# A change to a kernel

A Trainium2 kernel in raw Bass. Each change is traced through the code before it is run; then its result is given, and at the end why.

## The inputs

From the reference program:

~~~python
D_MODEL = 1024
BATCH = 1
SEQ = 256
DEPTH = 2
DEC_BATCH = 8
DEC_SEQ = 8
PAST_LEN = 256
PAGE_SIZE = 128
MIX_WIDTH = D_MODEL
N_MIXERS = 4
GROUP_WIDTH = MIX_WIDTH // N_MIXERS
HEAD_DIM = 64
ATT_HEADS = GROUP_WIDTH // HEAD_DIM
MOBA_BLOCK = 256
MOBA_TOP_K = 3
QUERY_BLOCK = 128
POOL_WINDOWS = (2, 4, 8, 16)
POOL_GROUP = GROUP_WIDTH // len(POOL_WINDOWS)
POOL_HIST = max(POOL_WINDOWS) - 1
CONV_WIDTH = 31
CONV_HIST = CONV_WIDTH - 1
GMLP_CHUNK = 128
GMLP_HEADS = 4
GMLP_HEAD_DIM = GROUP_WIDTH // GMLP_HEADS
IN_COLS = 3 * GROUP_WIDTH + GROUP_WIDTH + 2 * GROUP_WIDTH + 2 * GROUP_WIDTH
FFN_DIM = ((8 * D_MODEL // 3 + 127) // 128) * 128
RMS_EPS = 1e-6
LN_EPS = 1e-5
kernel_name = 'hymba_moba_pool_conv_gmlp_step'
~~~

The reference program's inputs, by name, type and shape:

~~~text
x_prompt: float32 [1, 256, 1024]
x_sample: float32 [8, 8, 1024]
cache_k: float32 [2, 20, 128, 4, 64]
cache_v: float32 [2, 20, 128, 4, 64]
state_pool: float32 [2, 8, 15, 256]
state_conv: float32 [2, 8, 30, 256]
page_table: int32 [8, 2]
ffn1_norm: float32 [2, 1024]
ffn1_w_gate: float32 [2, 1024, 2816]
ffn1_w_up: float32 [2, 1024, 2816]
ffn1_w_down: float32 [2, 2816, 1024]
mix_norm: float32 [2, 1024]
w_in: float32 [2, 1024, 2048]
q_norm: float32 [2, 64]
k_norm: float32 [2, 64]
pool_w: float32 [2, 4, 64, 64]
pool_scale: float32 [2, 256]
conv_w: float32 [2, 31, 256]
conv_b: float32 [2, 256]
conv_ln_g: float32 [2, 256]
conv_ln_b: float32 [2, 256]
conv_pw: float32 [2, 256, 256]
gate_norm: float32 [2, 256]
spatial_w: float32 [2, 4, 128, 128]
spatial_b: float32 [2, 4, 128]
w_out: float32 [2, 1024, 1024]
ffn2_norm: float32 [2, 1024]
ffn2_w_gate: float32 [2, 1024, 2816]
ffn2_w_up: float32 [2, 1024, 2816]
ffn2_w_down: float32 [2, 2816, 1024]
~~~

## The kernel

This version passes the check below. Parts that the changes do not touch are left out, as marked.

~~~python
from contextlib import ExitStack
import concourse.bass as bass
from concourse import mybir
F32 = mybir.dt.float32
F32R = mybir.dt.float32r
I32 = mybir.dt.int32
ALU = mybir.AluOpType
ACT = mybir.ActivationFunctionType
AX = mybir.AxisListType
P = 128
DEPTH, D_MODEL, FFN = 2, 1024, 2816
SEQ, DEC_B, DEC_T = 256, 8, 8
NS = DEC_B * DEC_T
TOK = SEQ + NS
PAST, PAGE = 256, 128
PAGES = PAST // PAGE
HEADS, HEAD = 4, 64
KEYS = PAST + DEC_T
POOL_HIST, CONV_W, CONV_HIST = 15, 31, 30
RMS_EPS, LN_EPS = 1e-6, 1e-5
SCALE = HEAD ** -0.5
DT = D_MODEL // P
FT = FFN // P
GT = 2
IT_G, IT_D, IT_I, IT_O = FT // 2, DT, 4, 2
BASE_G1 = 0
BASE_D1 = BASE_G1 + IT_G
BASE_I = BASE_D1 + IT_D
BASE_O = BASE_I + IT_I
# ... lines 30 to 35 left out
HALVES8 = ((0, 8), (0, 8), (8, 8), (8, 8))
# ... lines 37 to 39 left out
T_I = T_D1 + DT
# ... lines 41 to 44 left out
V_QG, V_KG, V_PS, V_CB, V_LG, V_LB, V_GG, V_CW = 0, 1, 2, 4, 6, 8, 10, 12
NV = V_CW + CONV_W * GT
# ... lines 47 to 53 left out
    def __init__(self, sem, per_layer, head=0):
        self.sem, self.per, self.head = sem, per_layer, head
    def at(self, layer, k):
        return layer * self.per + (k + self.head)
def hybrid_decoder(nc, xT, w8, w11, gains, vecs, consts, pool_w, conv_pw, sp_wT, sp_b,
# ... lines 59 to 61 left out
    with ctx:
# ... lines 63 to 94 left out
        vec = sb("vec", [P, DEPTH * NV])
# ... lines 96 to 102 left out
        conv_in = sb("conv_in", [P, GT, CONV_HIST + SEQ + DEC_B * (CONV_HIST + DEC_T)])
        pool_in = sb("pool_in", [P, GT, POOL_HIST + SEQ + DEC_B * (POOL_HIST + DEC_T)])
        conv_y = sb("conv_y", [P, GT, TOK])
# ... lines 106 to 112 left out
        prob = sb("prob", [P, HEADS, 3 * P])
# ... lines 114 to 117 left out
        z_v = sb("z_v", [P, GT, TOK], at=ffn_region)
        z_u = sb("z_u", [P, GT, TOK], at=ffn_region)
        z_w = sb("z_w", [P, GT, TOK], at=ffn_region)
        v_tok = sb("v_tok", [P, 2, GT * P], at=ffn_region)
        v_tok_s = sb("v_tok_s", [NS, GT * P], at=ffn_region)
        w_tok = sb("w_tok", [P, 2, GT * P], at=ffn_region)
        w_tok_s = sb("w_tok_s", [NS, GT * P], at=ffn_region)
        prob_t = sb("prob_t", [P, HEADS, 3 * P], at=norm_region)
# ... lines 126 to 134 left out
        pool_m = tmp[:, 6:8, :]
# ... lines 136 to 144 left out
        at, views = 0, {}
# ... lines 146 to 148 left out
        ident = views["ident"]
        bank = [ctx.enter_context(nc.psum_tensor(f"bank{i}", [P, 512], F32)) for i in range(8)]
        def sig(name, per_layer, head=0):
            return Signal(ctx.enter_context(nc.semaphore(name)), per_layer, head)
# ... lines 153 to 164 left out
        taken = sig("taken", TILES, 4)
# ... lines 166 to 175 left out
        h_ok = sig("h_ok", 2 * FT)
        h_hi_ok = sig("h_hi_ok", 2 * FT)
        h_lo_ok = sig("h_lo_ok", 2 * FT)
        zeros_ok = sig("zeros_ok", 0)
# ... lines 180 to 186 stand in the diff
        qk_inv = sig("qk_inv", 1)
        qk_rep = sig("qk_rep", 4)
        qk_ok = sig("qk_ok", 4)
        pads = sig("pads", 6)
        sp_ok = sig("sp_ok", 4)
        sp_rep = sig("sp_rep", 1)
        v_tr = sig("v_tr", 2)
        v_copied = sig("v_copied", 2)
# ... lines 195 to 199 left out
        p_tr = sig("p_tr", 4)
        p_copied = sig("p_copied", 4)
# ... lines 202 to 204 left out
        s_biased = sig("s_biased", 2)
# ... lines 206 to 215 left out
        gelu_ok = sig("gelu_ok", 4)
        gm_sq_ok = sig("gm_sq_ok", 2)
        gm_sum = sig("gm_sum", 1)
        gm_rt = sig("gm_rt", 1)
        gm_v = sig("gm_v", 3)
        gm_tr = sig("gm_tr", 2)
        gm_copied = sig("gm_copied", 2)
        gm_mm = sig("gm_mm", 2)
        gm_ok = sig("gm_ok", 2)
# ... lines 225 to 228 left out
        cv_mean = sig("cv_mean", 1)
        cv_cent = sig("cv_cent", 2)
        cv_sq = sig("cv_sq", 2)
        cv_var = sig("cv_var", 1)
        cv_rt = sig("cv_rt", 1)
        cv_ln = sig("cv_ln", 3)
        cv_act = sig("cv_act", 2)
# ... lines 236 to 241 stand in the diff
            rows = ap2d[:, hist + SEQ:hist + SEQ + DEC_B * width].rearrange("p (b t) -> p b t", b=DEC_B)
            return prompt, rows
        def batch(ap2d):
            return ap2d.rearrange("p (b t) -> p b t", b=DEC_B)
        def hold(engine, sem, value):
            engine.wait_ge(sem, value)
            engine.sem_inc(passed.sem, 1)
        block = ctx.enter_context(nc.Block())
        @block.sync
        def _(sp):
# ... lines 252 to 255 left out
            def load_slot(L, base, i, j, weights, row, halves):
                sp.wait_ge(split.sem, L * split.per + (base + i) * 4 + j + 1)
                first, count = halves[j]
                src = weights[bass.ds(row, 1), j % 2, :, first * P:(first + count) * P].rearrange("a p n -> (a p) n")
# ... lines 260 to 263 left out
            def load_small(L):
                hold(sp, states_out.sem, states_out.at(L, 0))
# ... lines 266 to 286 left out
            def store_states(L):
                layer = bass.ds(L, 1)
                sp.wait_ge(mix_ok.sem, mix_ok.at(L, mix_ok.per))
                sp.dma_start(kT[layer, :, :, :].rearrange("l c p t -> p (l c) t"), qk[:, 1:4:2, :]).then_inc(states_out.sem, 16)
                sp.dma_start(vT[layer, :, :, :].rearrange("l c p t -> p (l c) t"), z_v[:, :, :]).then_inc(states_out.sem, 16)
                sp.dma_start(poolT[layer, :, :, :].rearrange("l c p t -> p (l c) t"), pool_in[:, :, SEQ:SEQ + POOL_HIST]).then_inc(states_out.sem, 16)
                sp.dma_start(convT[layer, :, :, :].rearrange("l c p t -> p (l c) t"), conv_in[:, :, SEQ:SEQ + CONV_HIST]).then_inc(states_out.sem, 16)
                sp.dma_start(gateT[layer, :, :, :].rearrange("l c p t -> p (l c) t"), z_w[:, :, SEQ:TOK]).then_inc(states_out.sem, 16)
                for c in range(GT):
                    _, rows = split_tokens(pool_in[:, c, :], POOL_HIST + DEC_T, POOL_HIST)
                    sp.dma_start(pool_sT[layer, c, :, :, :].rearrange("l p b t -> (l p) b t"), rows[:, :, DEC_T:]).then_inc(states_out.sem, 16)
                    _, rows = split_tokens(conv_in[:, c, :], CONV_HIST + DEC_T, CONV_HIST)
                    for half in range(2):
                        sp.dma_start(conv_sT[layer, c, :, 4 * half:4 * half + 4, :].rearrange("l p b t -> (l p) b t"),
                                     rows[:, 4 * half:4 * half + 4, DEC_T:]).then_inc(states_out.sem, 16)
            load(0, BASE_G1, 0, w8, W8_G1, HALVES8)
            with sp.Fori(0, DEPTH) as L:
# ... lines 304 to 310 left out
                hold(sp, slots.sem, slots.at(L, 4 * BASE_I))
# ... lines 312 to 319 left out
                with sp.Fori(0, IT_G) as i:
                    load(L, BASE_G2, i, w8, L * W8_ROWS + W8_G2 + i, HALVES8)
                with sp.Fori(0, IT_D) as i:
                    load(L, BASE_D2, i, w11, L * W11_ROWS + IT_D + i, HALVES11)
                load(L + 1, BASE_G1, 0, w8, L * W8_ROWS + (W8_ROWS + W8_G1), HALVES8)
# ... lines 325 to 331 left out
        def _(pool):
            pool.sem_inc(split.sem, 4)
            def split_iteration(L, base, i, halves):
                for j in range(4):
                    count = halves[j][1]
# ... lines 337 to 342 stand in the diff
                pool.wait_ge(small_in.sem, small_in.at(L, 16 * SMALLS))
                steps = [0]
                def done(ins):
                    ins.then_inc(pool_step.sem, 1)
                    steps[0] += 1
                    hold(pool, pool_step.sem, pool_step.at(L, steps[0]))
                def add(dst, src, lanes, c, shift, lead):
                    done(pool.tensor_tensor(dst[lanes, c, lead:width], src[lanes, c, lead:width],
                                            src[lanes, c, lead - shift:width - shift], ALU.add))
                low, high, every = slice(0, 64), slice(64, P), slice(0, P)
                add(win1, pool_in, every, 0, 1, 1)
                add(win1, pool_in, every, 1, 1, 1)
                add(win2, pool_in, low, 0, 1, 1)
                add(win2, win1, high, 0, 2, 3)
                add(win2, win1, every, 1, 2, 3)
                add(win1, win2, every, 1, 4, 7)
                add(win2, win1, high, 1, 8, 15)
                done(pool.tensor_copy(win2[low, 1, 15:width], win1[low, 1, 15:width]))
                hold(pool, qk_ok.sem, qk_ok.at(L, 4))
# ... lines 362 to 368 left out
                done(pool.tensor_tensor(pool_m[:, :, 0:POOL_HIST + 1], win2[:, :, POOL_HIST:2 * POOL_HIST + 1], first, ALU.mult))
                done(pool.tensor_tensor(pool_m[:, :, 0:SEQ], pool_m[:, :, 0:SEQ],
                                        pool_in[:, :, POOL_HIST:POOL_HIST + SEQ], ALU.subtract))
                for c in range(GT):
                    _, rows = split_tokens(pool_in[:, c, :], POOL_HIST + DEC_T, POOL_HIST)
                    last = pool.tensor_tensor(batch(pool_m[:, c, SEQ:TOK]), batch(pool_m[:, c, SEQ:TOK]),
                                              rows[:, :, POOL_HIST:], ALU.subtract)
                last.then_inc(pool_step.sem, 1)
                assert steps[0] + 1 == pool_step.per
            pool.wait_ge(x_in[1].sem, 16)
            for d in range(DT // 2, DT):
                pool.tensor_tensor(tmp[:, d, :], x[:, d, :], x[:, d, :], ALU.mult).then_inc(squared_too.sem, 1)
            split_iteration(0, BASE_G1, 0, HALVES8)
            with pool.Fori(0, DEPTH) as L:
                with pool.Fori(1, IT_G) as i:
                    split_iteration(L, BASE_G1, i, HALVES8)
                with pool.Fori(0, IT_D) as i:
# ... lines 386 to 391 stand in the diff
                with pool.Fori(0, IT_G) as i:
                    split_iteration(L, BASE_G2, i, HALVES8)
                with pool.Fori(0, IT_D) as i:
                    split_iteration(L, BASE_D2, i, HALVES11)
                split_iteration(L + 1, BASE_G1, 0, HALVES8)
        @block.tensor
        def _(pe):
            pe.sem_inc(slots.sem, 4)
            def use_slot(L, base, i, j, out, k_tiles, in_hi, in_lo, first, last, before_k=None):
                pe.wait_ge(split.sem, L * split.per + (base + i) * 4 + (j + 1 + split.head))
                for n, k in enumerate(k_tiles):
# ... lines 403 to 408 left out
                    mm = pe.matmul(out, lo, in_hi[:, k, :], start=False, stop=last and end)
                mm.then_inc(slots.sem, 1)
            def bank_free(L, tile):
                pe.wait_ge(taken.sem, L * taken.per + tile + 1)
            def sum_squares(L, n):
                pe.wait_ge(consts_in.sem, 48)
                pe.wait_ge(summed.sem, L * summed.per + (n + 1) * (DT + 1))
                pe.matmul(bank[6][:, 0:TOK], views["ones"], sumsq[:, :], start=True, stop=True).then_inc(norm_sum.sem, 1)
            def column(L, base, tile0, norm, i, j, first=False):
                bank_free(L, i * 4 + (tile0 + j))
                ready = (lambda n, k: pe.wait_ge(xg_lo_ok.sem, L * xg_lo_ok.per + norm * DT + k + 1)) if first and j == 0 else None
# ... lines 420 to 425 left out
            def down(L, base, tile0, ffn):
                with pe.Fori(0, IT_D // 2) as i2:
                    for e in range(2):
                        i = i2 * 2 + e
                        pe.wait_ge(taken.sem, L * taken.per + i + (tile0 - 2 + 1 + 4))
# ... lines 431 to 437 left out
            def qk_sums(L):
                pe.wait_ge(qk_sq.sem, qk_sq.at(L, 4))
                hsum = views["hsum"].rearrange("p (t n) -> p t n", t=4)
                for t in range(4):
                    mm = pe.matmul(bank[4][0:8, 0:TOK], hsum[:, t, :], qk_square[:, t, :], start=t == 0, stop=t == 3)
                mm.then_inc(qk_sum.sem, 1)
# ... lines 444 to 448 left out
            def prompt_scores(L):
                pe.wait_ge(qk_ok.sem, qk_ok.at(L, 4))
                for h in range(HEADS):
                    c, lanes = h // 2, slice(64 * (h % 2), 64 * (h % 2) + 64)
                    for t in range(2):
                        mm = pe.matmul(bank[4 + h][:, t * P:t * P + (t + 1) * P], qk[lanes, 2 * c, t * P:(t + 1) * P],
                                       qk[lanes, 2 * c + 1, 0:(t + 1) * P], start=True, stop=True)
                    mm.then_inc(p_scores.sem, 1)
            def value_rows(L):
# ... lines 458 to 464 stand in the diff
                          w_sp[0:8, :, 0:DEC_T], start=True, stop=True).then_inc(sp_rep.sem, 1)
                for c in range(GT):
                    mm = pe.transpose(bank[1][0:NS, c * P:(c + 1) * P], z_v[:, c, SEQ:TOK], ident)
                mm.then_inc(v_tr.sem, 1)
            def batch_scores(L):
                pe.wait_ge(pads.sem, pads.at(L, 6))
                pe.wait_ge(kv_in.sem, kv_in.at(L, kv_in.per))
                for g in range(2):
                    pe.wait_ge(p_biased.sem, p_biased.at(L, g + 1))
                    for b4 in range(4):
                        b = 4 * g + b4
                        for c in range(GT):
                            mm = pe.matmul(bank[4 + g][32 * b4:32 * b4 + 32, 0:KEYS], q_pad[:, c, b, :], k_all[:, c, b, :],
                                           start=c == 0, stop=c == 1)
                    mm.then_inc(s_scores.sem, 1)
            def gate_square_sum(L):
                pe.wait_ge(gm_sq_ok.sem, gm_sq_ok.at(L, 2))
                pe.wait_ge(p_biased.sem, p_biased.at(L, 3))
                for c in range(GT):
                    mm = pe.matmul(bank[6][:, 0:TOK], views["ones"], gm_sq[:, c, :], start=c == 0, stop=c == 1)
# ... lines 485 to 491 stand in the diff
                mm.then_inc(cv_mean.sem, 1)
            def conv_variance(L):
                pe.wait_ge(cv_sq.sem, cv_sq.at(L, 2))
                for c in range(GT):
                    mm = pe.matmul(bank[7][:, 0:TOK], views["ones"], conv_sq[:, c, :], start=c == 0, stop=c == 1)
# ... lines 497 to 516 stand in the diff
                pe.wait_ge(v_copied.sem, v_copied.at(L, 1))
                for c in range(GT):
                    for h2 in range(2):
                        h, lanes = 2 * c + h2, slice(64 * h2, 64 * h2 + 64)
                        for t in range(2):
                            for kt in range(t + 1):
                                mm = pe.matmul(bank[4 + c][lanes, t * P:(t + 1) * P], v_tok[:, kt, h * 64:(h + 1) * 64],
                                               prob_t[:, h, (t + kt) * P:(t + kt + 1) * P], start=kt == 0, stop=kt == t)
                    mm.then_inc(p_att.sem, 1)
            def spatial_gates(L):
                pe.wait_ge(sp_ok.sem, sp_ok.at(L, 4))
                pe.wait_ge(v_copied.sem, v_copied.at(L, 2))
                pe.wait_ge(gm_copied.sem, gm_copied.at(L, 2))
                sel = views["gsel"].rearrange("p (c n) -> p c n", c=GT)
                for c in range(GT):
                    pe.matmul(bank[c][:, 0:TOK], sel[0:HEADS, c, :], bias_sp[:, :], start=True, stop=False, skip_group_check=True)
                    for h2 in range(2):
# ... lines 534 to 536 left out
                                      start=False, stop=False, skip_group_check=True)
                        mm = pe.matmul(bank[c][lanes, SEQ:TOK], w_tok_s[:, g * 64:(g + 1) * 64],
                                       w_sps[:, g, :, :].rearrange("p b t -> p (b t)"),
                                       start=False, stop=h2 == 1, skip_group_check=True)
# ... lines 541 to 546 stand in the diff
                    pe.transpose(bank[6 + g][0:NS, PAST:PAST + P], prob_new[:, g, :, :].rearrange("p b t -> p (b t)"),
                                 ident).then_inc(s_tr.sem, 1)
            def batch_attention(L):
                for g in range(2):
                    pe.wait_ge(s_copied.sem, s_copied.at(L, 2 * g + 2))
                    pe.matmul(bank[2 + g][:, 0:GT * P], prob_nt[:, g, :], v_tok_s[:, :], start=True, stop=False, skip_group_check=True)
                    for b4 in range(4):
                        for n in range(PAGES):
                            mm = pe.matmul(bank[2 + g][32 * b4:32 * b4 + 32, 0:GT * P],
# ... lines 556 to 558 left out
                    mm.then_inc(s_out.sem, 1)
            def batch_attention_transposes(L):
                pe.wait_ge(s_out_ok.sem, s_out_ok.at(L, 2))
                for c in range(GT):
                    for g in range(2):
                        mm = pe.transpose(bank[6][:, (2 * c + g) * P:(2 * c + g + 1) * P], out_s[:, g, c * P:(c + 1) * P], ident)
                mm.then_inc(s_out_tr.sem, 1)
            def pool_map(L):
                pe.wait_ge(s_out_ok.sem, s_out_ok.at(L, 2))
                pe.wait_ge(pool_step.sem, pool_step.at(L, pool_step.per))
                for c in range(GT):
                    pe.matmul(bank[(7, 3)[c]][:, 0:TOK], w_pool[:, c, :], pool_m[:, c, :], start=True, stop=True).then_inc(pool_mm.sem, 1)
            def conv_map(L):
                pe.wait_ge(mix_ok.sem, mix_ok.at(L, 2))
                pe.wait_ge(cv_act.sem, cv_act.at(L, 2))
                for m in range(GT):
                    for c in range(GT):
                        mm = pe.matmul(bank[4 + m][:, 0:TOK], w_pw[:, c, m * P:(m + 1) * P], conv_y[:, c, :], start=c == 0, stop=c == 1)
                    mm.then_inc(cv_pw.sem, 1)
            with pe.Fori(0, DEPTH) as L:
                gate_up(L, BASE_G1, T_G1, 0)
                down(L, BASE_D1, T_D1, 0)
                columns(L, BASE_I, T_I, 1, 0, first=True)
                columns(L, BASE_I, T_I, 1, 1)
                pe.wait_ge(small_in.sem, small_in.at(L, small_in.per))
                column(L, BASE_I, T_I, 1, 2, 0)
                column(L, BASE_I, T_I, 1, 2, 1)
                qk_sums(L)
                column(L, BASE_I, T_I, 1, 2, 2)
                column(L, BASE_I, T_I, 1, 2, 3)
                qk_spread(L)
                column(L, BASE_I, T_I, 1, 3, 0)
                prompt_scores(L)
                column(L, BASE_I, T_I, 1, 3, 1)
                batch_scores(L)
                gate_square_sum(L)
# ... lines 595 to 603 stand in the diff
                spatial_gates(L)
                batch_attention(L)
                pool_map(L)
                conv_map(L)
                batch_attention_transposes(L)
                with pe.Fori(0, IT_O) as i:
                    for j in range(4):
# ... lines 611 to 613 left out
                        use_slot(L, BASE_O, i, j, bank[j][:, 0:TOK], [k for k, _ in MIX_ORDER], mix_hi, mix_lo, True, True, ready)
# ... lines 615 to 617 left out
        def _(act):
# ... lines 619 to 622 left out
            def round_input(gain_col, d):
                act.activation(xg_hi[:, bass.ds(d, 1), :].rearrange("p a t -> p (a t)"), x[:, bass.ds(d, 1), :].rearrange("p a t -> p (a t)"),
                               ACT.Identity, scale=gain[:, bass.ds(gain_col, 1)]).then_inc(xg_hi_ok.sem, 1)
            def norm_input(gain_col, d, e, sum_count):
                round_input(gain_col, d)
                hold(act, summed.sem, sum_count)
                act.activation(square[:, e, :], x[:, bass.ds(d, 1), :].rearrange("p a t -> p (a t)"), ACT.Square).then_inc(squared.sem, 1)
            def round_slot(L, base, i, j, halves):
                count = halves[j][1]
                act.wait_ge(raw_in[j].sem, L * raw_in[j].per + (base + i) * 16 + 16)
                act.wait_ge(slots.sem, L * slots.per + (base + i) * 4 + j + 1)
                act.activation(w_hi[:, j, 0:count * P], raw[:, j, 0:count * P], ACT.Copy).then_inc(split_hi.sem, 1)
            def silu(L, i, m, tile0):
                act.wait_ge(taken.sem, L * taken.per + i * 4 + (tile0 + 2 * m + 1 + taken.head))
                act.activation(tmp[:, 2 + m, :], tmp[:, m, :], ACT.Silu).then_inc(silu_ok.sem, 1)
            def round_h(L, i, m, ffn):
                hold(act, h_ok.sem, L * h_ok.per + i * 2 + (ffn * FT + m + 1))
                act.activation(h_hi[:, bass.ds(i * 2 + m, 1), :].rearrange("p a t -> p (a t)"), tmp[:, 6 + m, :],
                               ACT.Copy).then_inc(h_hi_ok.sem, 1)
# ... lines 642 to 684 left out
            with act.Fori(0, DEPTH) as L:
# ... lines 686 to 689 left out
                def sigmoid(c):
                    act.wait_ge(taken.sem, taken.at(L, T_I + 2 * c + 2))
# ... lines 692 to 698 left out
                for t in range(4):
                    round_slot(L, BASE_I, 2, t, HALVES8)
                    act.wait_ge(taken.sem, taken.at(L, T_I + 4 + t + 1))
# ... lines 702 to 708 left out
                def gelu(z, tile):
                    act.wait_ge(taken.sem, taken.at(L, tile + 1))
                    act.activation(z, z, ACT.Gelu_apprx_tanh).then_inc(gelu_ok.sem, 1)
                for c in range(GT):
                    gelu(z_w[:, c, :], T_I + 9 + 2 * c)
                for c in range(GT):
                    act.wait_ge(gelu_ok.sem, gelu_ok.at(L, c + 1))
                    act.activation(gm_sq[:, c, :], z_w[:, c, :], ACT.Square).then_inc(gm_sq_ok.sem, 1)
                round_slot(L, BASE_O, 0, 0, HALVES8)
                gelu(z_u[:, 0, :], T_I + 12)
                act.wait_ge(p_max.sem, p_max.at(L, 3))
                for t in range(2):
                    for h in range(HEADS):
                        cols = slice(t * P, t * P + (t + 1) * P)
                        act.activation(prob[:, h, cols], prob[:, h, cols], ACT.Exp, bias=stat[:, 8 + 4 * t + h:9 + 4 * t + h],
                                       scale=SCALE, accum_out=stat[:, 16 + 4 * t + h:17 + 4 * t + h]).then_inc(p_exp.sem, 1)
                round_slot(L, BASE_O, 0, 1, HALVES8)
                act.wait_ge(s_max.sem, s_max.at(L, 2))
                for g in range(2):
                    act.activation(prob_s[:, g, :], prob_s[:, g, :], ACT.Exp, bias=stat[:, 34 + g:35 + g], scale=SCALE,
                                   accum_out=stat[:, 36 + g:37 + g]).then_inc(s_exp.sem, 1)
# ... lines 730 to 753 stand in the diff
                for g in range(2):
# ... lines 755 to 760 stand in the diff
                                   bias=vec[:, bass.ds(L * NV + (V_LB + c), 1)]).then_inc(cv_act.sem, 1)
                for c in range(GT):
                    act.wait_ge(gm_ok.sem, gm_ok.at(L, c + 1))
                    act.activation(mix_hi[:, 6 + c, :], gated[:, c, :], ACT.Copy).then_inc(gm_hi.sem, 1)
                for g in range(2):
                    act.wait_ge(s_out.sem, s_out.at(L, g + 1))
                    act.activation(out_s[:, g, :], bank[2 + g][:, 0:GT * P], ACT.Copy).then_inc(s_out_ok.sem, 1)
                for c in range(GT):
                    hold(act, pool_mm.sem, pool_mm.at(L, c + 1))
                    act.activation(mix_hi[:, 2 + c, :], bank[(7, 3)[c]][:, 0:TOK], ACT.Identity,
                                   scale=vec[:, bass.ds(L * NV + (V_PS + c), 1)]).then_inc(pool_hi.sem, 1)
                for c in range(GT):
                    act.wait_ge(cv_pw.sem, cv_pw.at(L, c + 1))
                    act.activation(mix_hi[:, 4 + c, :], bank[4 + c][:, 0:TOK], ACT.Copy).then_inc(cv_hi.sem, 1)
                act.wait_ge(s_att.sem, s_att.at(L, 4))
                act.activation(mix_hi[:, 0:2, SEQ:TOK], att_s[:, :, :], ACT.Copy).then_inc(s_att_hi.sem, 1)
# ... lines 777 to 782 left out
                hold(act, states_out.sem, states_out.at(L, states_out.per))
# ... lines 784 to 786 left out
        def _(dve):
# ... lines 788 to 796 left out
            def input_rest(gain_col, d, tile_count):
                one = x[:, bass.ds(d, 1), :].rearrange("p a t -> p (a t)")
                dve.wait_ge(xg_hi_ok.sem, tile_count + 1)
                dve.scalar_tensor_tensor(out=xg_lo[:, bass.ds(d, 1), :].rearrange("p a t -> p (a t)"), in0=one,
                                         scalar=gain[:, bass.ds(gain_col, 1)],
                                         in1=xg_hi[:, bass.ds(d, 1), :].bitcast(F32).rearrange("p a t -> p (a t)"),
                                         op0=ALU.mult, op1=ALU.subtract).then_inc(xg_lo_ok.sem, 1)
            def add_square(squares, signal, tile_count, sum_count):
                dve.wait_ge(signal.sem, tile_count + 1)
                dve.wait_ge(summed.sem, sum_count + 1)
                dve.tensor_tensor(sumsq[:, :], sumsq[:, :], squares, ALU.add).then_inc(summed.sem, 1)
# ... lines 808 to 831 left out
            def residual(L, base, tile0, norm, factor, tiles_an_iteration, banks):
                n_banks = len(banks)
                with dve.Fori(0, DT // n_banks) as i:
                    for e in range(n_banks):
# ... lines 836 to 839 left out
                        dve.scalar_tensor_tensor(out=one, in0=bank[banks[e]][:, 0:TOK], scalar=factor, in1=one,
                                                 op0=ALU.mult, op1=ALU.add).then_inc(taken.sem, 1)
# ... lines 842 to 845 left out
            for d in range(DT // 2):
                dve.tensor_tensor(tmp[:, d, :], x[:, d, :], x[:, d, :], ALU.mult).then_inc(squared_first.sem, 1)
# ... lines 848 to 850 left out
            def take(L, t, dst, b=None):
                dve.wait_ge(slots.sem, slots.at(L, 4 * BASE_I + t + 1))
                dve.tensor_tensor(dst, bank[t % 4][:, 0:TOK], rms[:, :], ALU.mult).then_inc(taken.sem, 1)
            def history(c):
                return split_tokens(conv_in[:, c, :], CONV_HIST + DEC_T, CONV_HIST)[1]
            def prompt_tap(L, k, c):
                dve.wait_ge(taps.sem, L * taps.per + k * GT + (c - 1))
                dve.scalar_tensor_tensor(out=conv_y[:, c, 0:SEQ], in0=conv_in[:, c, bass.ds(k, SEQ)],
                                         scalar=vec[:, bass.ds(L * NV + k * GT + (V_CW + c), 1)],
                                         in1=conv_y[:, c, 0:SEQ], op0=ALU.mult, op1=ALU.add).then_inc(taps.sem, 1)
            def prompt_taps(L, k0, k1):
                if k0 == 0:
                    for c in range(GT):
                        dve.wait_ge(glu_ok.sem, glu_ok.at(L, 2 * c + 1))
                        dve.tensor_scalar(conv_y[:, c, 0:SEQ], conv_in[:, c, 0:SEQ], vec[:, bass.ds(L * NV + (V_CW + c), 1)],
                                          vec[:, bass.ds(L * NV + (V_CB + c), 1)], ALU.mult, ALU.add).then_inc(taps.sem, 1)
                    k0 = 1
                assert (k1 - k0) % 5 == 0
                with dve.Fori(0, (k1 - k0) // 5) as i:
                    for u in range(5):
                        for c in range(GT):
                            prompt_tap(L, i * 5 + (k0 + u), c)
            def history_tap(L, k, c):
                y = batch(conv_y[:, c, SEQ:TOK])
                weight = vec[:, bass.ds(L * NV + k * GT + (V_CW + c), 1)]
                window = history(c)[:, :, bass.ds(k, DEC_T)]
                if isinstance(k, int) and k == 0:
                    dve.tensor_scalar(y, window, weight, vec[:, bass.ds(L * NV + (V_CB + c), 1)], ALU.mult, ALU.add).then_inc(batch_taps.sem, 1)
                else:
                    dve.wait_ge(batch_taps.sem, L * batch_taps.per + k * GT + (c - 1))
                    dve.scalar_tensor_tensor(out=y, in0=window, scalar=weight, in1=y, op0=ALU.mult, op1=ALU.add).then_inc(batch_taps.sem, 1)
            def gate_up_and_history(L, base, tile0, ffn):
                gate_up_step(L, base, tile0, ffn, 0)
                dve.wait_ge(small_in.sem, small_in.at(L, small_in.per))
                for c in range(GT):
                    history_tap(L, 0, c)
                with dve.Fori(1, IT_G) as i:
                    gate_up_step(L, base, tile0, ffn, i)
# ... lines 889 to 894 stand in the diff
                dve.tensor_tensor(w_sp[:, :, :], w_sp[:, :, :], views["tril"].rearrange("p (g t) -> p g t", g=1).to_broadcast([P, HEADS, P]),
                                  ALU.mult).then_inc(sp_ok.sem, 1)
                dve.tensor_copy(bias_sp[:, 0:SEQ].rearrange("p (n t) -> p n t", n=2),
                                b_sp[:, :].rearrange("p (n t) -> p n t", n=1).to_broadcast([HEADS, 2, P])).then_inc(sp_ok.sem, 1)
                dve.tensor_copy(batch(bias_sp[:, SEQ:TOK]),
                                b_sp[:, 0:DEC_T].rearrange("p (n t) -> p n t", n=1).to_broadcast([HEADS, DEC_B, DEC_T])).then_inc(sp_ok.sem, 1)
                residual(L, BASE_D1, T_D1, 1, 0.5, 1, (4, 5))
                invert_norm(L, 1)
                for c in range(GT):
                    take(L, 2 * c, z_a[:, c, :])
                    take(L, 2 * c + 1, z_g[:, c, :])
                for c in range(GT):
                    dve.wait_ge(glu_sig.sem, glu_sig.at(L, c + 1))
                    dve.tensor_tensor(conv_in[:, c, CONV_HIST:CONV_HIST + SEQ], z_a[:, c, 0:SEQ], z_g[:, c, 0:SEQ], ALU.mult).then_inc(glu_ok.sem, 1)
                    dve.tensor_tensor(history(c)[:, :, CONV_HIST:], batch(z_a[:, c, SEQ:TOK]), batch(z_g[:, c, SEQ:TOK]), ALU.mult).then_inc(glu_ok.sem, 1)
                def take_pool(c):
                    dve.wait_ge(slots.sem, slots.at(L, 4 * BASE_I + 8 + 2 * c + 1))
                    dve.tensor_tensor(pool_in[:, c, POOL_HIST:POOL_HIST + SEQ], bank[2 * c][:, 0:SEQ], rms[:, 0:SEQ], ALU.mult)
                    _, rows = split_tokens(pool_in[:, c, :], POOL_HIST + DEC_T, POOL_HIST)
                    dve.tensor_tensor(rows[:, :, POOL_HIST:], batch(bank[2 * c][:, SEQ:TOK]), batch(rms[:, SEQ:TOK]), ALU.mult).then_inc(taken.sem, 1)
# ... lines 915 to 927 left out
                for t in range(4):
                    dve.wait_ge(qk_rep.sem, qk_rep.at(L, t + 1))
                    dve.scalar_tensor_tensor(out=qk[:, t, :], in0=qk[:, t, :], scalar=vec[:, bass.ds(L * NV + (V_QG, V_KG)[t % 2], 1)],
                                             in1=bank[4 + t][:, 0:TOK], op0=ALU.mult, op1=ALU.mult).then_inc(qk_ok.sem, 1)
                dve.wait_ge(qk_ok.sem, qk_ok.at(L, 4))
                for c in range(GT):
                    for h2 in range(2):
                        lanes, h = slice(64 * h2, 64 * h2 + 64), 2 * c + h2
                        dve.tensor_copy(q_pad[lanes, c, :, h * DEC_T:(h + 1) * DEC_T], batch(qk[lanes, 2 * c, SEQ:TOK])).then_inc(pads.sem, 1)
                    dve.tensor_copy(k_all[:, c, :, PAST:KEYS], batch(qk[:, 2 * c + 1, SEQ:TOK])).then_inc(pads.sem, 1)
                prompt_taps(L, 21, 26)
                take(L, 12, z_u[:, 0, :])
                for h in range(HEADS):
                    dve.wait_ge(p_scores.sem, p_scores.at(L, h + 1))
                    dve.scalar_tensor_tensor(out=prob[:, h, :], in0=views["dist"], scalar=2.0 ** (-8.0 * (h + 1) / HEADS) / SCALE,
                                             in1=bank[4 + h][:, 0:3 * P], op0=ALU.mult, op1=ALU.add).then_inc(p_biased.sem, 1)
                dve.wait_ge(p_biased.sem, p_biased.at(L, 4))
                dve.tensor_reduce(stat[:, 0:4], prob[:, :, 0:P], AX.X, ALU.max).then_inc(p_max.sem, 1)
                dve.tensor_reduce(stat[:, 4:8], prob[:, :, P:3 * P], AX.X, ALU.max).then_inc(p_max.sem, 1)
# ... lines 947 to 959 stand in the diff
                dve.wait_ge(s_biased.sem, s_biased.at(L, 2))
                dve.tensor_reduce(stat[:, 32:34], prob_s[:, :, :], AX.X, ALU.max).then_inc(s_max.sem, 1)
                dve.wait_ge(s_max.sem, s_max.at(L, 1))
                dve.tensor_scalar(stat[:, 34:36], stat[:, 32:34], -SCALE, None, ALU.mult).then_inc(s_max.sem, 1)
                dve.wait_ge(p_exp.sem, p_exp.at(L, 8))
                dve.reciprocal(stat[:, 24:32], stat[:, 16:24]).then_inc(p_norm.sem, 1)
                dve.wait_ge(p_norm.sem, p_norm.at(L, 1))
                for t in range(2):
                    cols, n = slice(t * P, t * P + (t + 1) * P), (t + 1) * P
# ... lines 969 to 976 stand in the diff
                                             in1=gm_root[:, :], op0=ALU.mult, op1=ALU.mult).then_inc(gm_v.sem, 1)
                dve.wait_ge(s_exp.sem, s_exp.at(L, 2))
                dve.reciprocal(stat[:, 38:40], stat[:, 36:38]).then_inc(s_norm.sem, 1)
# ... lines 980 to 990 stand in the diff
                                  views["newm"].rearrange("p (g b t) -> p g b t", g=2, b=DEC_B), ALU.mult).then_inc(s_norm.sem, 1)
                dve.wait_ge(cv_rt.sem, cv_rt.at(L, 1))
                dve.reciprocal(conv_root[:, :], conv_root[:, :]).then_inc(cv_ln.sem, 1)
                dve.wait_ge(cv_ln.sem, cv_ln.at(L, 1))
                for c in range(GT):
                    dve.tensor_tensor(conv_y[:, c, :], conv_y[:, c, :], conv_root[:, :], ALU.mult).then_inc(cv_ln.sem, 1)
                dve.wait_ge(sp_rep.sem, sp_rep.at(L, 1))
                dve.wait_ge(v_copied.sem, v_copied.at(L, 2))
                dve.tensor_tensor(w_sps[:, :, :, :],
                                  bank[1][0:NS, 256:288].rearrange("p (g b t) -> p g b t", g=HEADS, b=1).to_broadcast([NS, HEADS, DEC_B, DEC_T]),
                                  views["bmask"][0:NS, :].rearrange("p (g b t) -> p g b t", g=1, b=DEC_B).to_broadcast([NS, HEADS, DEC_B, DEC_T]),
                                  ALU.mult).then_inc(sp_ok.sem, 1)
                def low_part(c, out_lo, src, out_hi):
                    dve.tensor_tensor(out_lo, src, out_hi.bitcast(F32), ALU.subtract).then_inc(mix_ok.sem, 1)
# ... lines 1005 to 1010 stand in the diff
                for c in range(GT):
                    dve.wait_ge(gm_hi.sem, gm_hi.at(L, c + 1))
                    low_part(c, mix_lo[:, 6 + c, :], gated[:, c, :], mix_hi[:, 6 + c, :])
                for c in range(GT):
                    dve.wait_ge(pool_hi.sem, pool_hi.at(L, c + 1))
                    dve.scalar_tensor_tensor(out=mix_lo[:, 2 + c, :], in0=bank[(7, 3)[c]][:, 0:TOK],
                                             scalar=vec[:, bass.ds(L * NV + (V_PS + c), 1)], in1=mix_hi[:, 2 + c, :].bitcast(F32),
                                             op0=ALU.mult, op1=ALU.subtract).then_inc(mix_ok.sem, 1)
# ... lines 1019 to 1022 left out
                for c in range(GT):
                    for h2 in range(2):
                        lanes, h = slice(64 * h2, 64 * h2 + 64), 2 * c + h2
                        src = bank[6][lanes, 2 * c * P:2 * (c + 1) * P].rearrange("p (b n) -> p b n", b=DEC_B)[:, :, h * DEC_T:(h + 1) * DEC_T]
# ... lines 1027 to 1031 left out
                hold(dve, states_out.sem, states_out.at(L, states_out.per))
# ... lines 1033 to 1071 left out
def kernel(**inputs):
# ... lines 1073 to 1145 left out
    def rows(t):
# ... lines 1147 to 1157 left out
~~~

## The check

Each version is built for the chip and then run in the instruction-level simulator with its race detector on. The run must end, and the outputs must be finite and agree with the reference within bounds. A version can fail by a data race, a semaphore race, a deadlock, NaN or inf, wrong values, a read of memory that it has not written, or a refusal by the build. The simulator fills memory that was never written with NaN and refuses most reads of bytes that still belong to an earlier tile.

## Change 1, to the kernel above

~~~diff
--- before.py
+++ after.py
@@ -180,7 +180,8 @@
         glu_sig = sig("glu_sig", 2)
         glu_ok = sig("glu_ok", 4)
         taps = sig("taps", 2 * CONV_W)
-        batch_taps = sig("batch_taps", 2 * CONV_W)
+        batch_taps = sig("batch_taps", 2 * (CONV_HIST - DEC_T + 1))
+        late_taps = sig("late_taps", 2 * DEC_T)
         qk_sq = sig("qk_sq", 4)
         qk_sum = sig("qk_sum", 1)
         qk_rt = sig("qk_rt", 1)
@@ -236,6 +237,7 @@
         cv_pw = sig("cv_pw", 2)
         cv_hi = sig("cv_hi", 2)
         mix_ok = sig("mix_ok", 9)
+        P_TR_BANK = (4, 5, 6, 0)
         MIX_ORDER = ((6, 3), (7, 4), (2, 5), (3, 6), (4, 7), (5, 8), (0, 9), (1, 9))
         def split_tokens(ap2d, width, hist):
             prompt = ap2d[:, 0:hist + SEQ]
@@ -337,6 +339,22 @@
                     pool.wait_ge(split_hi.sem, L * split_hi.per + (base + i) * 4 + j + 1)
                     pool.tensor_tensor(w_lo[:, j, 0:count * P], raw[:, j, 0:count * P],
                                        w_hi[:, j, 0:count * P].bitcast(F32), ALU.subtract).then_inc(split.sem, 1)
+            def late_history_taps(L):
+                pool.wait_ge(qk_ok.sem, qk_ok.at(L, 4))
+                pool.wait_ge(glu_ok.sem, glu_ok.at(L, 4))
+                hold(pool, batch_taps.sem, batch_taps.at(L, batch_taps.per))
+                rows = conv_in[:, :, CONV_HIST + SEQ:].rearrange("p c (b t) -> p c b t", b=DEC_B)
+                sums = conv_y[:, :, SEQ:TOK].rearrange("p c (b t) -> p c b t", b=DEC_B)
+                products = pool_m[:, :, SEQ:TOK].rearrange("p c (b t) -> p c b t", b=DEC_B)
+                for n in range(DEC_T):
+                    k = CONV_HIST - DEC_T + 1 + n
+                    weights = vec[:, bass.ds(L * NV + (V_CW + k * GT), GT)].rearrange("p (c b t) -> p c b t", b=1, t=1)
+                    if n:
+                        hold(pool, late_taps.sem, late_taps.at(L, 2 * n))
+                    pool.tensor_tensor(products, rows[:, :, :, k:k + DEC_T], weights.to_broadcast([P, GT, DEC_B, DEC_T]),
+                                       ALU.mult).then_inc(late_taps.sem, 1)
+                    pool.wait_ge(late_taps.sem, late_taps.at(L, 2 * n + 1))
+                    pool.tensor_tensor(sums, sums, products, ALU.add).then_inc(late_taps.sem, 1)
             def window_sums(L):
                 width = POOL_HIST + SEQ + DEC_B * (POOL_HIST + DEC_T)
                 pool.wait_ge(taken.sem, taken.at(L, T_I + 11))
@@ -386,6 +404,7 @@
                     split_iteration(L, BASE_D1, i, HALVES11)
                 with pool.Fori(0, IT_I) as i:
                     split_iteration(L, BASE_I, i, HALVES8)
+                late_history_taps(L)
                 window_sums(L)
                 with pool.Fori(0, IT_O) as i:
                     split_iteration(L, BASE_O, i, HALVES8)
@@ -458,7 +477,7 @@
                 pe.wait_ge(taken.sem, taken.at(L, T_O))
                 for c in range(GT):
                     for t in range(2):
-                        mm = pe.transpose(bank[0][:, t * 2 * P + c * P:t * 2 * P + (c + 1) * P], z_v[:, c, t * P:(t + 1) * P], ident)
+                        mm = pe.transpose(bank[3][:, t * 2 * P + c * P:t * 2 * P + (c + 1) * P], z_v[:, c, t * P:(t + 1) * P], ident)
                 mm.then_inc(v_tr.sem, 1)
                 pe.wait_ge(sp_ok.sem, sp_ok.at(L, 3))
                 pe.matmul(bank[1][0:NS, 256:288].rearrange("p (g t) -> p g t", g=HEADS), views["e8"][0:8, :],
@@ -485,7 +504,7 @@
                 mm.then_inc(gm_sum.sem, 1)
             def conv_mean(L):
                 pe.wait_ge(taps.sem, taps.at(L, taps.per))
-                pe.wait_ge(batch_taps.sem, batch_taps.at(L, batch_taps.per))
+                pe.wait_ge(late_taps.sem, late_taps.at(L, late_taps.per))
                 pe.wait_ge(p_biased.sem, p_biased.at(L, 4))
                 for c in range(GT):
                     mm = pe.matmul(bank[7][:, 0:TOK], views["ones"], conv_y[:, c, :], start=c == 0, stop=c == 1)
@@ -497,20 +516,21 @@
                 mm.then_inc(cv_var.sem, 1)
             def prompt_attention_transposes(L):
                 pe.wait_ge(p_norm.sem, p_norm.at(L, 3))
+                pe.wait_ge(s_biased.sem, s_biased.at(L, 2))
+                pe.wait_ge(gm_rt.sem, gm_rt.at(L, 1))
                 for h in range(HEADS):
-                    before = ((s_biased, 1), (s_biased, 2), (gm_rt, 1), (cv_rt, 1))[h]
-                    pe.wait_ge(before[0].sem, before[0].at(L, before[1]))
                     for n in range(3):
-                        mm = pe.transpose(bank[4 + h][:, n * P:(n + 1) * P], prob[:, h, n * P:(n + 1) * P], ident)
+                        mm = pe.transpose(bank[P_TR_BANK[h]][:, n * P:(n + 1) * P], prob[:, h, n * P:(n + 1) * P], ident)
                     mm.then_inc(p_tr.sem, 1)
             def gate_value_rows(L):
+                pe.wait_ge(p_copied.sem, p_copied.at(L, 3))
                 pe.wait_ge(gm_v.sem, gm_v.at(L, 3))
                 for c in range(GT):
                     for t in range(2):
                         mm = pe.transpose(bank[2][:, t * 2 * P + c * P:t * 2 * P + (c + 1) * P], z_w[:, c, t * P:(t + 1) * P], ident)
                 mm.then_inc(gm_tr.sem, 1)
                 for c in range(GT):
-                    mm = pe.transpose(bank[3][0:NS, c * P:(c + 1) * P], z_w[:, c, SEQ:TOK], ident)
+                    mm = pe.transpose(bank[6][0:NS, c * P:(c + 1) * P], z_w[:, c, SEQ:TOK], ident)
                 mm.then_inc(gm_tr.sem, 1)
             def prompt_attention(L):
                 pe.wait_ge(p_copied.sem, p_copied.at(L, 4))
@@ -541,6 +561,8 @@
                     mm.then_inc(gm_mm.sem, 1)
             def batch_probabilities(L):
                 pe.wait_ge(s_norm.sem, s_norm.at(L, 3))
+                pe.wait_ge(gm_copied.sem, gm_copied.at(L, 2))
+                pe.wait_ge(cv_rt.sem, cv_rt.at(L, 1))
                 for g in range(2):
                     for n in range(PAGES):
                         pe.transpose(bank[6 + g][:, n * P:(n + 1) * P], prob_s[:, g, n * P:(n + 1) * P], ident)
@@ -595,9 +617,9 @@
                 column(L, BASE_I, T_I, 1, 3, 2)
                 conv_mean(L)
                 column(L, BASE_I, T_I, 1, 3, 3)
-                conv_variance(L)
                 prompt_attention_transposes(L)
                 value_rows(L)
+                conv_variance(L)
                 gate_value_rows(L)
                 prompt_attention(L)
                 batch_probabilities(L)
@@ -730,24 +752,23 @@
                 act.wait_ge(gm_sum.sem, gm_sum.at(L, 1))
                 act.activation(gm_root[:, :], bank[6][:, 0:TOK], ACT.Sqrt, bias=eps_rms, scale=1.0 / (GT * P)).then_inc(gm_rt.sem, 1)
                 round_slot(L, BASE_O, 0, 2, HALVES8)
-                gelu(z_u[:, 1, :], T_I + 14)
                 for c in range(GT):
                     act.wait_ge(cv_cent.sem, cv_cent.at(L, c + 1))
                     act.activation(conv_sq[:, c, :], conv_y[:, c, :], ACT.Square).then_inc(cv_sq.sem, 1)
+                for h in range(HEADS):
+                    act.wait_ge(p_tr.sem, p_tr.at(L, h + 1))
+                    act.activation(prob_t[:, h, :], bank[P_TR_BANK[h]][:, 0:3 * P], ACT.Copy).then_inc(p_copied.sem, 1)
+                act.wait_ge(v_tr.sem, v_tr.at(L, 1))
+                act.activation(v_tok[:, :, :].rearrange("p t n -> p (t n)"), bank[3][:, :], ACT.Copy).then_inc(v_copied.sem, 1)
+                act.wait_ge(v_tr.sem, v_tr.at(L, 2))
+                act.activation(v_tok_s[:, :], bank[1][0:NS, 0:GT * P], ACT.Copy).then_inc(v_copied.sem, 1)
                 act.wait_ge(cv_var.sem, cv_var.at(L, 1))
                 act.activation(conv_root[:, :], bank[7][:, 0:TOK], ACT.Sqrt, bias=eps_ln, scale=1.0 / (GT * P)).then_inc(cv_rt.sem, 1)
-                round_slot(L, BASE_O, 0, 3, HALVES8)
-                for h in range(HEADS):
-                    act.wait_ge(p_tr.sem, p_tr.at(L, h + 1))
-                    act.activation(prob_t[:, h, :], bank[4 + h][:, 0:3 * P], ACT.Copy).then_inc(p_copied.sem, 1)
-                act.wait_ge(v_tr.sem, v_tr.at(L, 1))
-                act.activation(v_tok[:, :, :].rearrange("p t n -> p (t n)"), bank[0][:, :], ACT.Copy).then_inc(v_copied.sem, 1)
-                act.wait_ge(v_tr.sem, v_tr.at(L, 2))
-                act.activation(v_tok_s[:, :], bank[1][0:NS, 0:GT * P], ACT.Copy).then_inc(v_copied.sem, 1)
                 act.wait_ge(gm_tr.sem, gm_tr.at(L, 1))
                 act.activation(w_tok[:, :, :].rearrange("p t n -> p (t n)"), bank[2][:, :], ACT.Copy).then_inc(gm_copied.sem, 1)
                 act.wait_ge(gm_tr.sem, gm_tr.at(L, 2))
-                act.activation(w_tok_s[:, :], bank[3][0:NS, 0:GT * P], ACT.Copy).then_inc(gm_copied.sem, 1)
+                act.activation(w_tok_s[:, :], bank[6][0:NS, 0:GT * P], ACT.Copy).then_inc(gm_copied.sem, 1)
+                round_slot(L, BASE_O, 0, 3, HALVES8)
                 for c in range(GT):
                     act.wait_ge(p_att.sem, p_att.at(L, c + 1))
                     act.activation(mix_hi[:, c, 0:SEQ], bank[4 + c][:, 0:SEQ], ACT.Copy).then_inc(p_att_hi.sem, 1)
@@ -755,6 +776,7 @@
                     act.wait_ge(s_tr.sem, s_tr.at(L, g + 1))
                     act.activation(prob_st[:, g, :], bank[6 + g][:, 0:PAST], ACT.Copy).then_inc(s_copied.sem, 1)
                     act.activation(prob_nt[:, g, :], bank[6 + g][0:NS, PAST:PAST + P], ACT.Copy).then_inc(s_copied.sem, 1)
+                gelu(z_u[:, 1, :], T_I + 14)
                 for c in range(GT):
                     hold(act, cv_ln.sem, cv_ln.at(L, c + 2))
                     act.activation(conv_y[:, c, :], conv_y[:, c, :], ACT.Silu, scale=vec[:, bass.ds(L * NV + (V_LG + c), 1)],
@@ -889,6 +911,9 @@
                     for u in range(2):
                         for c in range(GT):
                             history_tap(L, i * 2 + (u - 1), c)
+                for k in range(2 * IT_G - 1, CONV_HIST - DEC_T + 1):
+                    for c in range(GT):
+                        history_tap(L, k, c)
             with dve.Fori(0, DEPTH) as L:
                 invert_norm(L, 0)
                 gate_up_and_history(L, BASE_G1, T_G1, 0)
@@ -947,13 +972,9 @@
                 dve.wait_ge(p_max.sem, p_max.at(L, 2))
                 dve.tensor_scalar(stat[:, 8:16], stat[:, 0:8], -SCALE, None, ALU.mult).then_inc(p_max.sem, 1)
                 take(L, 13, z_v[:, 0, :])
-                dve.wait_ge(glu_ok.sem, glu_ok.at(L, 4))
-                for k in range(2 * IT_G - 1, CONV_W):
-                    if k >= 26:
-                        for c in range(GT):
-                            prompt_tap(L, k, c)
+                for k in range(26, CONV_W):
                     for c in range(GT):
-                        history_tap(L, k, c)
+                        prompt_tap(L, k, c)
                 for g in range(2):
                     dve.wait_ge(s_scores.sem, s_scores.at(L, g + 1))
                     dve.tensor_tensor(prob_s[:, g, :], bank[4 + g][:, 0:KEYS], views["alibi"], ALU.add).then_inc(s_biased.sem, 1)
@@ -969,8 +990,13 @@
                     inv = stat[:, 24 + 4 * t:28 + 4 * t].rearrange("p (h n) -> p h n", n=1).to_broadcast([P, HEADS, n])
                     dve.tensor_tensor(prob[:, :, cols], prob[:, :, cols], inv, ALU.mult).then_inc(p_norm.sem, 1)
                 take(L, 14, z_u[:, 1, :])
+                dve.wait_ge(cv_mean.sem, cv_mean.at(L, 1))
+                for c in range(GT):
+                    dve.scalar_tensor_tensor(out=conv_y[:, c, :], in0=bank[7][:, 0:TOK], scalar=-1.0 / (GT * P), in1=conv_y[:, c, :],
+                                             op0=ALU.mult, op1=ALU.add).then_inc(cv_cent.sem, 1)
                 dve.wait_ge(gm_rt.sem, gm_rt.at(L, 1))
                 dve.reciprocal(gm_root[:, :], gm_root[:, :]).then_inc(gm_v.sem, 1)
+                take(L, 15, z_v[:, 1, :])
                 dve.wait_ge(gm_v.sem, gm_v.at(L, 1))
                 for c in range(GT):
                     dve.scalar_tensor_tensor(out=z_w[:, c, :], in0=z_w[:, c, :], scalar=vec[:, bass.ds(L * NV + (V_GG + c), 1)],
@@ -980,11 +1006,6 @@
                 dve.wait_ge(s_norm.sem, s_norm.at(L, 1))
                 dve.tensor_tensor(prob_s[:, :, :], prob_s[:, :, :],
                                   stat[:, 38:40].rearrange("p (g n) -> p g n", n=1).to_broadcast([P, 2, KEYS]), ALU.mult).then_inc(s_norm.sem, 1)
-                dve.wait_ge(cv_mean.sem, cv_mean.at(L, 1))
-                for c in range(GT):
-                    dve.scalar_tensor_tensor(out=conv_y[:, c, :], in0=bank[7][:, 0:TOK], scalar=-1.0 / (GT * P), in1=conv_y[:, c, :],
-                                             op0=ALU.mult, op1=ALU.add).then_inc(cv_cent.sem, 1)
-                take(L, 15, z_v[:, 1, :])
                 dve.wait_ge(s_norm.sem, s_norm.at(L, 2))
                 dve.tensor_tensor(prob_new[:, :, :, :],
                                   prob_s[:, :, PAST:KEYS].rearrange("p g (b t) -> p g b t", b=1).to_broadcast([P, 2, DEC_B, DEC_T]),
@@ -1005,6 +1026,7 @@
                 for c in range(GT):
                     dve.wait_ge(p_att_hi.sem, p_att_hi.at(L, c + 1))
                     low_part(c, mix_lo[:, c, 0:SEQ], bank[4 + c][:, 0:SEQ], mix_hi[:, c, 0:SEQ])
+                dve.wait_ge(gelu_ok.sem, gelu_ok.at(L, 4))
                 for c in range(GT):
                     dve.wait_ge(gm_mm.sem, gm_mm.at(L, c + 1))
                     dve.tensor_tensor(gated[:, c, :], z_u[:, c, :], bank[c][:, 0:TOK], ALU.mult).then_inc(gm_ok.sem, 1)
~~~

### Trace

1. Diff, in order.
   - Semaphores: `batch_taps` shrinks to 2*(30-8+1)=46 per layer; `late_taps` is new, 16 per layer.
   - `P_TR_BANK = (4, 5, 6, 0)` is new.
   - Pool: `late_history_taps` reads `conv_in`, `vec`; writes `pool_m` tail and `conv_y` tail; it runs before `window_sums`.
   - PE: prompt value transposes go to bank 3; `conv_mean` waits `late_taps`; probability transposes use banks 4, 5, 6, 0; the batch gate rows go to bank 6; `batch_probabilities` gains two waits; `conv_variance` moves after `value_rows`.
   - ACT: copies precede `cv_rt`; the last `round_slot` and the gelu of `z_u[:,1]` move later.
   - DVE: taps 21 and 22 move into FFN1; taps 23 to 30 leave; `cv_cent` and take 15 move earlier; a `gelu_ok` wait is added.

2. Are all 31 batch taps still applied once? DVE does k=0, then i=1 gives k=1,2; i=5 gives 9,10; i=10 gives 19,20. The added `range(2 * IT_G - 1, CONV_HIST - DEC_T + 1)` is range(21,23). That is 23 taps, 46 increments, equal to the new `per`. Pool does k=23+n, n=0..7, ending at 30. Window 22:30 touches history only; 23:31 is the first to touch a new column, so moving 21 and 22 before the GLU is sound. The last window is 30:38, exactly the row width 38. The view `conv_in[:, :, 286:]` has 590-286=304=8*38 columns and matches `split_tokens`.

3. Do the `late_taps` values line up? n=0: multiply gives 1, wait 1, add gives 2. n=3: hold 6, multiply 7, wait 7, add 8. n=7: hold 14, multiply 15, wait 15, add 16. PE waits 16. Each product is rewritten only after the previous add completed. In layer 1 the base is 16. One engine increments it, so no ambiguity arises.

4. Operands of the Pool instructions: all three have P plus dims [2,8,8], the weights broadcast by zero steps from two adjacent `vec` columns V_CW+k*2. Everything is SBUF, and elementwise work stays on each core's own partitions. Are the inputs ready? Pool has no direct `small_in` wait here, but `batch_taps` 46 comes from DVE after its `small_in.per` wait, which covers the histories. `glu_ok` 4 covers both new-column writes. `conv_y` tail was last written by DVE taps counted in 46.

5. Is `pool_m` free for products? The old code first wrote it after `qk_ok` 4, and the new function waits the same value plus `glu_ok` 4. The aliases of `tmp` are left out. `window_sums` later overwrites the tail on the same Pool queue, after several `pool_step` waits; these follow the last add in queue order, with each core on its own partitions. `small_in` and `taken` waits guard other buffers of that function. This closes as far as printed.

6. Does removing `dve.wait_ge(glu_ok.sem, glu_ok.at(L, 4))` expose the prompt taps? Taps 26..30 read prompt columns, written at increments 1 and 3; `prompt_taps` with k0=0 already waited `2 * c + 1`, so 1 and 3. The row writes are now read by Pool, under its own wait. `conv_mean` waits `taps.per` 62 and `late_taps` 16, then DVE centres `conv_y` after `cv_mean`, which carries the Pool writes with it.

7. Can Pool waiting on `qk_ok` starve PE? Pool finishes all four BASE_I splits before the new function, so column (3,3) has its weights. `qk_ok` needs columns of i=2 and the norm chain, none of which wait for Pool past that point. `conv_mean` then waits for Pool, with no `window_sums` result in between.

8. Bank occupancy on PE.
   - Banks 4 and 5: batch scores were read by DVE at `s_biased` 2, now waited up front.
   - Bank 6: the gate square sum was read at `gm_rt` 1, waited.
   - Bank 0: tile 12 was taken by DVE before the `p_norm` 3 operation in its FIFO, which PE waits.
   - Bank 3: tile 15 is covered by `taken.at(L, T_O)`; the value copy out raises `v_copied` 1, waited in `prompt_attention` before `batch_attention` uses bank 3.
   - Bank 6 again: `gate_value_rows` waits `p_copied` 3, which is h=2, the bank 6 user.
   - Banks 6 and 7 in `batch_probabilities`: `gm_copied` 2 and `cv_rt` 1 are the ACT reads of each.
   - Bank 7 between: `cv_sq` 2 follows both `cv_cent` reads.
   - Bank 0 in `spatial_gates`: `p_copied` 4 was waited before. Bank 1: `v_copied` 2, and `sp_ok` 4 follows the DVE read of columns 256:288.
   The Trainium skill's PSUM page makes two engines in one bank and quadrant an error; every pair here has a wait.

9. Does the new order make a cycle? DVE: take 14 needs column (3,2); `cv_mean` needs taps, late taps and `p_biased`, all earlier; `gm_rt` needs ACT, which has passed `s_max` and `gm_sum`; take 15 needs column (3,3), whose only DVE need is tile 11 taken. ACT: after `gm_rt` and round (0,2) it waits `cv_cent`, which DVE issues before `gm_rt`-dependent work. Then `p_tr` (PE waits `p_norm` 3, `s_biased` 2, `gm_rt` 1, all earlier), `v_tr` (take 15), `cv_var` (`cv_sq` issued earlier), `gm_tr` (`p_copied` 3, `gm_v` 3). PE `prompt_attention` needs `p_copied` 4 and `v_copied` 1, both before it. No loop appears.

10. Gelu moved: increments are z_w0, z_w1, z_u0, z_u1, so 4 is the last. ACT reaches it after `p_att` and `s_tr`; `s_tr` needs `s_norm` 3, `gm_copied` 2 and `cv_rt` 1, none after DVE's new wait. DVE waits 4 before reading `z_u` for `gated`. The slot (0,3) round moved later only delays the output projection.

11. Earlier `prob_t` writes: they can now precede `conv_variance`'s read of `conv_sq`. Whether `conv_sq` shares bytes with `prob_t` lies in lines left out; nothing printed says so. Other norm inputs were last read by PE columns, before the transposes. `conv_root` cannot share it, since in the old code it was live while `prob_t` was written.

12. Forecast: the counts close, every reused bank has its reader's wait, and no cycle was found. The riskiest new access is the bank 6 write of `w_tok_s` rows, closed by `pe.wait_ge(p_copied.sem, p_copied.at(L, 3))`, with `gm_copied` 2 guarding its next reuse. The remaining doubt is the unseen aliasing of `pool_m` and `conv_sq`. A pass is expected.

Verdict before the run: it passes the check (chance of passing: 81 in 100).

### Result

The version passed the check.

## Why change 1 passed

A near version failed with a data race:

~~~text
RaceCondition: Single-core race (core 0)
READ(z_u_85) without proper synchronization with prior op WRITE(z_u_85) which is Activation instruction #210, but this READ is only synchronized with Activation instructions through #205.
Prior Instruction I-3843 : ACT Activation wait:S[taken]>=R[Activation_tmp_3840] out=[dt.float32@z_u_85_set+320:[[640, 128], [1, 320]]] in=[dt.float32@z_u_85_set+320:[[640, 128], [1, 320]], 0, 1, 0] func=ActivationFunctionType.Gelu_apprx_tanh  update:S[gelu_ok]++1
[cut]
~~~

From that version to this one:

~~~diff
--- before.py
+++ after.py
@@ -1027,4 +1027,5 @@
                     dve.wait_ge(p_att_hi.sem, p_att_hi.at(L, c + 1))
                     low_part(c, mix_lo[:, c, 0:SEQ], bank[4 + c][:, 0:SEQ], mix_hi[:, c, 0:SEQ])
+                dve.wait_ge(gelu_ok.sem, gelu_ok.at(L, 4))
                 for c in range(GT):
                     dve.wait_ge(gm_mm.sem, gm_mm.at(L, c + 1))
~~~

The place where this change could most easily break is the late gelu of `z_u[:, 1, :]`. Before the change ACT issued `gelu(z_u[:, 1, :], T_I + 14)` ahead of the `cv_sq` squares, the `cv_rt` square root and the copies. PE then waited on later ACT work, so DVE's waits up to `gm_mm` carried the gelu along with them.

The change puts the gelu after the `s_copied` copies. `spatial_gates` waits `sp_ok` 4, `v_copied` 2 and `gm_copied` 2, and all the ACT work behind these now precedes the gelu. DVE's own last ACT wait there, `p_att_hi`, also precedes it. So `gm_mm` no longer implies the gelu, while DVE reads `z_u[:, c, :]` for `gated`.

`dve.wait_ge(gelu_ok.sem, gelu_ok.at(L, 4))` restores the order: the gelus run z_w 0, z_w 1, z_u 0, z_u 1, so 4 is the last.

The near version differs by that line alone. Its message names the pair: a READ of `z_u_85` against the Gelu_apprx_tanh write, Activation #210, with the READ ordered only through #205. The gap of five fits the two `prob_st` and two `prob_nt` copies plus the gelu after the second `p_att_hi` copy. The rule, that a cross-engine read needs a wait covering the write, comes from the message and the Trainium skill's overview.

The trace in hindsight. The forecast was right. Step 10 decided it: it counted the four gelus and tied the DVE wait to the read of `z_u`. Step 12 instead called the bank 6 write of `w_tok_s` the riskiest access; the near version shows the gelu wait to be load-bearing.

Step 9 holds: DVE does issue `cv_cent` ahead of its `gm_rt` wait, and ACT's wait on `cv_cent` closes no cycle.

Steps 5 and 11 rested on left-out lines, the aliasing of `pool_m` and `conv_sq`; the pass settles both for the simulator only. On a chip: not run.

To carry over. When an engine's in-place write is moved later in its queue, recount for each reader on another engine which semaphore value still covers that write, since waits on that engine's other work may have carried it only by the old order.
